# A change to a kernel

A Trainium2 kernel in raw Bass. Each change is traced through the code before it is run; then its result is given, and at the end why.

## The inputs

From the reference program:

~~~python
D_MODEL = 1024
BATCH = 1
SEQ = 512
DEPTH = 2
DEC_BATCH = 8
DEC_SEQ = 1
PAST_LEN = 2048
PAGE_SIZE = 128
N_A_LAYERS = DEPTH // 2
N_B_LAYERS = DEPTH - N_A_LAYERS
SSM_GROUP = 16
SSM_GROUPS = D_MODEL // SSM_GROUP
SSM_STATE = 64
DT_MIN = 0.001
DT_MAX = 0.1
N_HEADS = 16
QK_NOPE = 64
QK_ROPE = 32
V_HEAD = 64
Q_LORA = 512
KV_LORA = 256
ROPE_THETA = 10000.0
Q_BLOCK = 128
SM_SCALE = 1.0 / math.sqrt(QK_NOPE + QK_ROPE)
NEG_INF = -1e30
PEER_HEADS = 8
N_KEYS = 128
N_EXPERTS = N_KEYS * N_KEYS
PEER_D_KEY = 256
PEER_TOPK = 16
PEER_TOKEN_BLOCK = 128
EPS = 1e-6
kernel_name = "yoco_s5_mla_peer_adaln_step"
~~~

The reference program's inputs, by name, type and shape:

~~~text
x_prompt: float32 [1, 512, 1024]
x_sample: float32 [8, 1, 1024]
state_ssm_re: float32 [1, 8, 64, 64]
state_ssm_im: float32 [1, 8, 64, 64]
cache_kv_latent: float32 [160, 128, 256]
cache_k_rope: float32 [160, 128, 32]
page_table: int32 [8, 16]
c_prompt: float32 [1, 1024]
c_sample: float32 [8, 1024]
w_mod: float32 [2, 1024, 6144]
b_mod: float32 [2, 6144]
g_norm: float32 [2, 2, 1024]
ssm_a_re: float32 [1, 64, 64]
ssm_a_im: float32 [1, 64, 64]
ssm_log_dt: float32 [1, 64]
ssm_b_re: float32 [1, 64, 64, 16]
ssm_b_im: float32 [1, 64, 64, 16]
ssm_c_re: float32 [1, 64, 16, 64]
ssm_c_im: float32 [1, 64, 16, 64]
ssm_d: float32 [1, 1024]
ssm_w_glu: float32 [1, 1024, 2048]
w_mod_kv: float32 [1024, 2048]
b_mod_kv: float32 [2048]
g_kv_norm: float32 [1024]
w_dkv: float32 [1024, 256]
g_ckv: float32 [256]
w_kr: float32 [1024, 32]
w_ukv: float32 [256, 16, 128]
w_dq: float32 [1, 1024, 512]
g_cq: float32 [1, 512]
w_uq: float32 [1, 512, 1536]
w_o: float32 [1, 1024, 1024]
peer_w_q: float32 [2, 1024, 2048]
peer_keys: float32 [2, 8, 2, 128, 128]
peer_u: float32 [2, 16384, 1024]
peer_v: float32 [2, 16384, 1024]
w_mod_final: float32 [1024, 2048]
b_mod_final: float32 [2048]
g_final: float32 [1024]
~~~

## The kernel

This version passes the check below. Parts that the changes do not touch are left out, as marked.

~~~python
from contextlib import ExitStack
import numpy as np
import concourse.bass as bass
from concourse import mybir
F32 = mybir.dt.float32
I32 = mybir.dt.int32
U32 = mybir.dt.uint32
ALU = mybir.AluOpType
ACT = mybir.ActivationFunctionType
AX = mybir.AxisListType
P = 128
D = 1024
# ... lines 13 to 15 left out
NB = 8
# ... lines 17 to 49 left out
def program(nc, a):
    with ExitStack() as ctx:
# ... lines 52 to 57 left out
        psum = ctx.enter_context(nc.psum_tensor("psum", [P, 8, 512], F32))
        def at(off, n, p0=0, p1=P):
            assert off + n <= ARENA, (off, n)
            return arena[p0:p1, off:off + n]
# ... lines 62 to 94 left out
        MS = o; o += D
# ... lines 96 to 151 left out
        HALF = G // 2
# ... lines 153 to 196 left out
        s_lw = sem("late_weights_loaded")
# ... lines 198 to 338 left out
        s_pw = sem("peer_weights_loaded")
        s_pmod = sem("peer_mods_loaded")
        s_ph = sem("peer_input_ready")
# ... lines 342 to 368 left out
        def slot_no(t, m):
            layer, b = divmod(t, 5)
            return layer * (NTILE * P + SGRP) + b * P + m
        ATTENTION_STEPS = [("asq", 0), ("amean", 1), ("aroot", 1), ("anorm", 2, 3), ("aturn", 4, 5),
                           ("acopy", 5, 6), ("adkv", 6, 7), ("adq", 8, 9, 10, 11), ("alsq", 9, 13),
                           ("almean", 14), ("alroot", 14), ("alat", 15, 16), ("alturn", 16, 17),
                           ("alcopy", 17, 18), ("auq", 19, 20, 21, 22, 23, 24), ("aqcopy", 25),
                           ("arot", 26, 27), ("ahturn", 28, 29), ("ahcopy", 30)]
        SAMPLE_STEPS = [("asq", 0), ("amean", 0), ("aroot", 0), ("anorm", 2, 3), ("aturn", 3, 4), ("acopy", 4, 5),
                        ("sadkq", 6), ("alsq", 8, 9), ("almean", 10), ("alroot", 10), ("alat", 11, 12),
                        ("alturn", 13, 14), ("alcopy", 14, 15), ("sauq", 20), ("aqcopy", 21), ("arot", 22, 23),
                        ("sahturn", 25), ("ahcopy", 26)]
        def peer_plan(layer):
            t0 = 5 * layer
            plan = []
            beside = [[] for _ in range(256)]
            if layer == 0:
                beside[45].append(("amods", P, 1))
                beside[138].append(("amods", NB, 2))
                for j, m0 in enumerate((48, 75, 102, 132)):
                    for step, *ms in ATTENTION_STEPS:
                        for i, m in enumerate(ms):
                            beside[m0 + m].append((step, j, i))
                for step, *ms in SAMPLE_STEPS:
                    for i, m in enumerate(ms):
                        beside[138 + m].append((step, 4, i))
            def prep(t, extra, m0):
                for m, what in enumerate(("squares", "means", "roots", "norm", "shifted")):
                    extra[m0 + m].append((what, t))
                extra[m0 + 7].append(("turn", t, 0))
                extra[m0 + 8].append(("turn", t, 1))
                extra[m0 + 9].append(("turned", t))
                if t % 5 == 4:
                    for k in range(KD):
                        extra[m0 + 11 + k].append(("squery", t, k))
                    for m, what in enumerate(("squeried", "sturn", "sturned", "sscore", "sscored")):
                        extra[m0 + 20 + 2 * m].append((what, t))
                    return
                for m in range(4):
                    for q in range(4):
                        extra[m0 + 11 + 5 * m + q].append(("query", t, m, q))
                    wait = 0 if t == t0 and m == 0 else 1
                    extra[m0 + 15 + wait + 5 * m].append(("queried", t, m))
                    extra[m0 + 15 + 3 * wait + 5 * m].append(("score", t, m))
                    extra[m0 + 15 + 5 * wait + 5 * m].append(("scored", t, m))
            first = [[] for _ in range(64)]
            prep(t0, first, 0)
            ahead = 21 if layer else 26
            for steps in first[:ahead]:
                plan += steps
            plan += [("top", t0, 0, part) for part in range(6)]
            plan += [("shift", t0, 0, 1), ("exps", t0, 0, 1), ("gates", t0, 0, 1)]
            for b in range(5):
                t = t0 + b
# ... lines 423 to 429 stand in the diff
                            m = 1 + m if layer or m < 6 else 7 + int(1.5 * (m - 6))
                            extra[m].append(("top", t0, h, part))
                        if h in (1, 3, 7):
                            h0 = {1: 1, 3: 2, 7: 4}[h]
                            extra[m].append(("shift", t0, h0, h + 1))
                            extra[m + 1].append(("exps", t0, h0, h + 1))
                            extra[m + 2].append(("gates", t0, h0, h + 1))
                    if layer == 0:
                        for u in range(4, len(UNITS)):
                            m = 4 * (u - 3) - 3
                            for piece in range(4):
                                extra[m + piece].append(("glu", u, piece))
                            extra[m + 4].append(("gate", u))
                            extra[m + 5].append(("gsum", u))
                        extra[100].append(("smods",))
                if t == 1:
                    for m in range(12):
                        extra[1 + int(1.3 * m)].append(("top", t, 6 + m // 6, m % 6))
                    extra[16].append(("shift", t, 6, 8))
                    extra[17].append(("exps", t, 6, 8))
                    extra[18].append(("gates", t, 6, 8))
                if b:
                    for i in range(4):
                        extra[1 + i // 2 if t == 4 else 1 + i].append(("out", t - 1, i))
                    extra[3 if t == 4 else 5].append(("added", t - 1))
                    if layer:
                        for m, what in enumerate(("fsquares", "fmeans", "froots", "final", "shifted_out")):
                            extra[min(6 + m, slots_of(t) - 1)].append((what, t - 1))
                if b < 4:
                    at_ = 58 if t == 0 else 40 if b == 0 else 10
                    prep(t + 1, extra, at_)
                    at_ += 22 if b < 3 else 30
                    gap = 1.25 if t == 0 else 1.3 if b == 0 else 1.5 if b == 3 else 1.75
                    heads = 6 if t == 0 else heads_of(t + 1)
                    for m in range(6 * heads):
                        extra[at_ + int(gap * m)].append(("top", t + 1, *divmod(m, 6)))
                    at_ += int(gap * 6 * heads)
                    extra[at_].append(("shift", t + 1, 0, heads))
                    extra[at_ + 1].append(("exps", t + 1, 0, heads))
                    extra[at_ + 2].append(("gates", t + 1, 0, heads))
                if layer == 0 and b >= 3:
                    for m in range(slots_of(t)):
                        extra[m] += beside[P * (b - 3) + m]
                for m in range(slots_of(t)):
                    plan += extra[m] + [("slot", t, m)]
            plan += [("out", t0 + 4, 0), ("added", t0 + 4)]
            if layer == 0:
                for steps in beside[P + SGRP:]:
                    plan += steps
            if layer:
                plan += [(what, t0 + 4) for what in ("fsquares", "fmeans", "froots", "final", "shifted_out")]
            return plan
        EARLY = ([(what, 5) for what in ("squares", "means", "roots", "norm", "shifted", "turned")]
                 + [("turn", 5, 0), ("turn", 5, 1), ("queried", 5, 0), ("score", 5, 0), ("scored", 5, 0)]
                 + [("query", 5, 0, q) for q in range(4)] + [("top", 5, 0, part) for part in range(6)])
# ... lines 485 to 525 left out
        OO = o; o += D
# ... lines 527 to 531 left out
        PPB = [PP, PP + SEQ, OO, OO + SEQ]
# ... lines 533 to 635 left out
        s_fl = sem("first_rows_and_mods_loaded")
# ... lines 637 to 659 left out
        s_cs = sem("sample_scores")
# ... lines 661 to 666 left out
        s_mg = sem("merge_steps")
# ... lines 668 to 675 left out
        def _(sp):
# ... lines 677 to 717 left out
            for b in range(2):
                sp.wait_ge(s_modst[b], 16 * (NMB // 2))
            sp.dma_start(at(GA, D), mod_dram[0:1, 2 * D:3 * D].partition_broadcast(P)).then_inc(s_x5, 16)
            sp.dma_start(at(GAS, D, 0, NB), mod_dram[1:NC9, 2 * D:3 * D]).then_inc(s_x1r, 16)
            sp.wait_ge(s_wglu, 16)
            sp.wait_ge(s_mm, len(ROUNDS))
            for q in (1, 2):
                sp.dma_start(at(WGLU[q], QW), a["w_glu"][:, QW * q:QW * (q + 1)]
                             ).then_inc(s_lw if q == 1 else s_wglu, 16)
            sp.dma_start(at(X1[0], D), a["x_prompt"][0:P]).then_inc(s_x5, 16)
            sp.dma_start(at(PMOD, 2 * D), mod_dram[0:1, 3 * D:5 * D].partition_broadcast(P)).then_inc(s_pmod, 16)
            sp.dma_start(at(PTMP, D), a["g_norm"][1:2, :].partition_broadcast(P)).then_inc(s_pmod, 16)
            sp.dma_start(at(WGLU[3], QW), a["w_glu"][:, QW * 3:QW * 4]).then_inc(s_wglu, 16)
            sp.wait_ge(s_out, 32)
            sp.dma_start(at(KEYS, 2 * PH * P), a["peer_keys"][0]).then_inc(s_pw, 16)
            for m in range(4):
                if m == 0:
                    sp.wait_ge(s_zt, 4)
                if m == 1:
                    sp.wait_ge(s_gm, 2)
                sp.dma_start(at(WQ0[m], QW), a["peer_wq"][0][:, QW * m:QW * (m + 1)]
                             ).then_inc(s_lw if m else s_pw, 16)
            for j in (1, 2, 3):
                sp.dma_start(at(X1[j], D), a["x_prompt"][P * j:P * (j + 1)]).then_inc(s_x1r, 16)
            sp.wait_ge(s_zt, 5)
            sp.dma_start(at(X1S, D, 0, NB), a["x_sample"]).then_inc(s_x1r, 16)
            sp.wait_ge(s_pq, 4)
            sp.dma_start(at(WGLU[0], QW), a["w_glu"][:, 0:QW]).then_inc(s_wglu, 16)
            def glu_beside_experts():
                for m, q in enumerate((1, 2, 3, 0)):
                    sp.wait_ge(s_gm, units_done(q))
                    peer_weights(0, m)
                    if m == 1:
                        sp.wait_ge(s_x1, x1_no(4))
                        sp.dma_start(x1s_dram, at(X1S, D, 0, NB)).then_inc(s_out, 16)
                for j in (2, 3):
                    sp.wait_ge(s_x1, x1_no(j))
                    sp.dma_start(x1_dram[P * j:P * (j + 1)], at(X1[j], D)).then_inc(s_out, 16)
                sp.dma_start(at(PMOD + 2 * D, D), mod_dram[0:1, 5 * D:6 * D].partition_broadcast(P)
                             ).then_inc(s_pmod, 16)
                sp.dma_start(at(PMOD + 3 * D, 3 * D, 0, NB), mod_dram[1:NC9, 3 * D:6 * D]).then_inc(s_pmod, 16)
                sp.wait_ge(s_out, 32 + 48)
                sp.dma_start(at(HSP, D, 0, NB), a["g_norm"][1:2, :].partition_broadcast(NB)).then_inc(s_pmod, 16)
            def peer_loads(layer):
                c0 = (layer * 6 + 3) * D
                sp.dma_start(at(PMOD, 3 * D), mod_dram[0:1, c0:c0 + 3 * D].partition_broadcast(P)
                             ).then_inc(s_pmod, 16)
                sp.dma_start(at(PMOD + 3 * D, 3 * D, 0, NB), mod_dram[1:NC9, c0:c0 + 3 * D]).then_inc(s_pmod, 16)
                sp.dma_start(at(HSP, D), a["g_norm"][2 * layer + 1:2 * layer + 2, :].partition_broadcast(P)
                             ).then_inc(s_pmod, 16)
            def final_loads():
                sp.dma_start(at(FMOD, 2 * D), mod_dram[0:1, 14 * D:16 * D].partition_broadcast(P)
                             ).then_inc(s_mm1, 16)
                sp.dma_start(at(FG, D), a["g_final"].partition_broadcast(P)).then_inc(s_mm1, 16)
# ... lines 772 to 778 stand in the diff
                stage = f"peer{layer}"
                def load(t):
                    b = t % 5
                    if t % 5 >= 2:
                        sp.wait_ge(s_xn, out_no(t - 2))
                    src = x_in[P * b:P * (b + 1)] if b < 4 else xs_in
                    sp.dma_start(at(XT + (t % 2) * D, D, 0, rows_of(t)), src).then_inc(s_rld[t % 2], 16)
                def store(t):
                    b = t % 5
                    sp.wait_ge(s_xn, out_no(t) + layer)
                    dst = x_out[P * b:P * (b + 1)] if b < 4 else xs_out
                    sp.dma_start(dst, at(FOUT if layer else HT + (t % 2) * D, D, 0, rows_of(t))
                                 ).then_inc(s_rst[t % 2], 16)
                t0 = 5 * layer
                if layer == 0:
                    glu_beside_experts()
                else:
                    load(t0)
                    load(t0 + 1)
                    final_loads()
                for b in range(5):
                    t = t0 + b
                    if b == 3 and layer:
                        sp.wait_ge(s_ph, t + 1)
                        sp.dma_start(at(FMODS, 2 * D, 0, NB), mod_dram[1:NC9, 14 * D:16 * D]).then_inc(s_mm1, 16)
                    if b == 3:
                        ts_ = t0 + 4
                        sp.wait_ge(s_ph, ts_ + 1)
                        sp.dma_start(ph_dram, at(HT + (ts_ % 2) * D, D, 0, NB)).then_inc(s_shs, 16)
                        sp.wait_ge(s_shs, 16 * (layer + 1))
                        for q in range(NB):
                            sp.dma_start(at(HSP, D, 16 * q, 16 * q + 16),
                                         ph_dram[q:q + 1, :].partition_broadcast(16)).then_inc(s_shb, 16)
                        if layer == 0:
                            attention_weights()
                        sp.wait_ge(s_idx, 8 * (ts_ + 1))
                        for m in range(4):
                            sp.dma_start(idx_dram[:, 32 * m:32 * m + 32],
                                         at(IDXP + (ts_ % 2) * P, 32, 32 * m, 32 * m + NB).bitcast(I32)
                                         ).then_inc(s_sdr, 16)
                        sp.wait_ge(s_sdr, 128 * layer + 64)
                        sp.dma_start(at(IXS, SGRP).bitcast(I32),
                                     idx_dram.rearrange("b (s c) -> (b s) c", c=SGRP)).then_inc(s_sld, 16)
                        sp.wait_ge(s_g, exp_no(ts_, 0))
                        for m in range(4):
                            sp.dma_start(gw_dram[:, 32 * m:32 * m + 32],
                                         at(PG + (ts_ % 2) * P, 32, 32 * m, 32 * m + NB)).then_inc(s_sdr, 16)
                        sp.wait_ge(s_sdr, 128 * (layer + 1))
                        sp.dma_start(at(GS, SGRP), gw_dram.rearrange("b (s c) -> (b s) c", c=SGRP)
                                     ).then_inc(s_gs, 16)
                        if layer == 0:
                            attention_beside_experts()
                    if b + 2 < 5:
                        load(t + 2)
# ... lines 833 to 859 left out
            def attention_weights():
# ... lines 861 to 873 left out
                sp.dma_start(at(WUQ, a["w_uq"].shape[1]), a["w_uq"]).then_inc(s_lw, 16)
                sp.wait_ge(s_hin, 2)
                rows_in(1)
            def attention_beside_experts():
                latent_store(0)
                queries_spill(0)
                sp.wait_ge(s_hin, 4)
                rows_in(2)
                latent_store(1)
                queries_spill(1)
                latent_store(2)
                queries_spill(2)
                for m in (2, 3, 4):
                    n_ = slot_no(4, m)
                    sp.wait_ge(freed[n_ % RING], n_ // RING + 1)
                mod_rows(NB, s_mm1)
                gains(NB)
            def attention_sync():
                latent_store(3)
                sp.wait_ge(s_yp, 5)
                sp.wait_ge(s_mmr, 2)
                sp.wait_ge(s_qsp, 48)
                for j in range(NTILE - 1):
                    sp.dma_start(qtm[0:QKD, :, P * j:P * (j + 1)], q_dram[:, j]).then_inc(s_lw, 16)
                sp.wait_ge(s_hin, 10)
                for j in (3, 4):
                    sp.wait_ge(s_rst[j % 2], row_no(STORES, "peer0", j))
                for dst, src, rows in ((WK, "w_k", P), (WV, "w_v", P), (WKT, "w_kt", NOPE)):
                    n_ = a[src].shape[1]
                    sp.dma_start(at(dst, n_, 0, rows), a[src]).then_inc(s_lw, 16)
                latent_store(4)
                sp.wait_ge(s_tqh, 5)
                sp.wait_ge(s_tlc, 10)
                sp.dma_start(at(WO, KD * D), a["w_o"]).then_inc(s_mw, 16)
                sp.dma_start(at(MH, D), mod_dram[0:1, 8 * D:9 * D].partition_broadcast(P)).then_inc(s_mw, 16)
                for g in range(4):
                    sp.dma_start(at(MH + D, 256, 32 * g, 32 * g + NB),
                                 mod_dram[1:NC9, 8 * D + 256 * g:8 * D + 256 * (g + 1)]).then_inc(s_mw, 16)
                for j in range(5):
                    if j == 2 or j == 3 or j == 4:
                        sp.wait_ge(s_rst[j % 2], row_no(STORES, "residual", j - 2))
                    else:
                        sp.wait_ge(s_hin, 10)
                    if j < 4:
                        sp.dma_start(at(MX + (j % 2) * D, D), x2_dram[P * j:P * (j + 1)]).then_inc(s_rld[j % 2], 16)
                    else:
                        for g in range(4):
                            sp.dma_start(at(X4, 256, 32 * g, 32 * g + NB), x2s_dram[:, 256 * g:256 * (g + 1)]
                                         ).then_inc(s_rld[0], 16)
                    if j >= 1:
                        attention_store(j - 1)
                sp.wait_ge(s_rst[1], row_no(STORES, "residual", 3))
                sp.dma_start(at(FX, D), x3_dram[0:P]).then_inc(s_fl, 16)
                sp.dma_start(at(FSC, D), mod_dram[0:1, 10 * D:11 * D].partition_broadcast(P)).then_inc(s_fl, 16)
# ... lines 928 to 935 stand in the diff
                sp.wait_ge(s_yy, 5)
                peer_weights(1, 2)
                peer_weights(1, 3)
                attention_store(4)
                for i in range(2):
                    sp.wait_ge(s_rst[i], row_no(STORES, "residual", 4 - i))
                    sp.wait_ge(s_kvs[i], 32 * (3 - i))
            def attention_store(j):
                sp.wait_ge(s_x3, j + 1)
                if j < 4:
                    sp.dma_start(x3_dram[P * j:P * (j + 1)], at(MX + (j % 2) * D, D)).then_inc(s_rst[j % 2], 16)
                    return
                for g in range(4):
                    sp.dma_start(x3s_dram[:, 256 * g:256 * (g + 1)], at(X4, 256, 32 * g, 32 * g + NB)
                                 ).then_inc(s_rst[0], 16)
            peer_tiles(0, x1_dram, x1s_dram, x2_dram, x2s_dram)
            attention_sync()
            peer_loads(1)
            peer_tiles(1, x3_dram, x3s_dram, a["out_y_p"], a["out_y_s"])
        @block.gpsimd
        def _(pool):
            pool.memset(ones, 1.0).then_inc(s_const, 1)
            pool.wait_ge(s_h5, 2)
            pool.memset(u2[:, :, CH:UC], 0.0).then_inc(s_tz, 1)
            pool.dma_start(mod_a, a["ssm_d"].partition_broadcast(P)).then_inc(s_dld, 16)
            wait_copied(pool, ("s", 0))
            pool.memset(u2[96:P - GP, :, CH + NB:UC], 0.0).then_inc(s_tz, 1)
            for b in range(2):
                pool.wait_ge(s_modmm[b], MOD_ONE)
            for c in range(1, 4):
                pool.memset(toep[32 * c:32 * c + 32, :, 0:32 * c], 0.0).then_inc(s_tz, 1)
            def gather(t, m, ix):
                n_ = slot_no(t, m)
                r = n_ % RING
                if n_ >= RING:
                    pool.wait_ge(freed[r], n_ // RING)
                else:
                    pool.wait_ge(s_pq, n_ // 2 + 1)
                pool.indirect_dma_start(ring[r], None, a[f"peer_uv{t // 5}"],
                                        bass.IndirectOffsetOnAxis(ap=ix, axis=0)).then_inc(landed[r], 16)
            def peer_gathers(layer):
                for t in range(5 * layer, 5 * layer + 4):
                    idx = at(IDXP + (t % 2) * P, P).bitcast(I32)
                    for m in range(P):
                        if m % TOPK == 0:
                            pool.wait_ge(s_idx, 8 * t + m // TOPK + 1)
                        gather(t, m, idx[:, m:m + 1])
                ixs = at(IXS, SGRP).bitcast(I32)
                pool.wait_ge(s_sld, 16 * (layer + 1))
                for m in range(SGRP):
                    gather(5 * layer + 4, m, ixs[:, m:m + 1])
            def scaled_probabilities():
                for n_ in range(NTILE * NH):
                    pp = at(PPB[n_ % 4], P * (n_ // NH + 1))
# ... lines 990 to 1021 left out
        def _(act):
# ... lines 1023 to 1151 left out
            def peer_squares(t):
                R = rows_of(t)
                if t == 5:
                    act.wait_ge(s_fl, 48)
# ... lines 1156 to 1389 left out
            def attention_act():
# ... lines 1391 to 1440 left out
                act.wait_ge(s_mg, 2)
                act.activation(at(EX, 5 * 32, 0, NB), at(EX, 5 * 32, 0, NB), ACT.Exp).then_inc(s_mg, 1)
                peer_queried(5, 0)
                peer_scored(5, 0)
                act.wait_ge(s_mg, 13)
# ... lines 1446 to 1453 left out
            def cache_copy(b, n_):
# ... lines 1455 to 1458 left out
                if b >= 2:
                    act.wait_ge(s_cs, b - 1)
# ... lines 1461 to 1466 left out
        def _(dve):
# ... lines 1468 to 1565 left out
            for s in range(TC - 1):
                k = TC - 1 - s
                part = (tmp_v, tmp_g)[s % 2]
                both(dve.tensor_tensor(bl[:, :, s, :], bbar_re, ca[:, k, :].unsqueeze(2).to_broadcast(shape), ALU.mult),
                     dve.tensor_tensor(part, bbar_im, bb[:, k, :].unsqueeze(2).to_broadcast(shape), ALU.mult))
                ins = dve.tensor_tensor(bl[:, :, s, :], bl[:, :, s, :], part, ALU.add)
# ... lines 1572 to 1632 left out
            for lo in (1, 2, 4, 8):
# ... lines 1634 to 1637 left out
                part = at(MS + D, lo * HALF).rearrange("p (t g) -> p t g", t=lo)
                tt(dst_re, src_re, step_re, ALU.mult)
                tt(part, src_im, step_im, ALU.mult)
                tt(dst_re, dst_re, part, ALU.subtract)
                tt(dst_im, src_re, step_im, ALU.mult)
                tt(part, src_im, step_re, ALU.mult)
                tt(dst_im, dst_im, part, ALU.add)
# ... lines 1645 to 1775 left out
            def peer_shifted(t):
                R = rows_of(t)
                if t == 5:
                    dve.wait_ge(s_fl, 64)
                    dve.tensor_tensor(at(FX, D), at(FX, D), at(FSH, D), ALU.add).then_inc(s_ph, 1)
                    dve.wait_ge(s_ph, 6)
                    return
                h, sh = at(HT + (t % 2) * D, D, 0, R), at(PMOD + (0 if R == P else 3 * D), D, 0, R)
                dve.tensor_tensor(h, h, sh, ALU.add).then_inc(s_ph, 1)
                dve.wait_ge(s_ph, t + 1)
            def best16(chains, half):
                steps = (lambda x, v, i: dve.max(v[:, 0:8], x), lambda x, v, i: dve.max_index(i[:, 0:8], v[:, 0:8], x),
                         lambda x, v, i: dve.match_replace(x, v[:, 0:8], x, -3.0e38),
                         lambda x, v, i: dve.max(v[:, 8:16], x), lambda x, v, i: dve.max_index(i[:, 8:16], v[:, 8:16], x))
                for m, step in enumerate(steps[0:3] if half == 0 else steps[3:5]):
# ... lines 1791 to 1796 left out
            def peer_top(t, h, part):
                R = P
                last = PH // heads_of(t)
                topv = at(TOPV, 2 * TOPK, 0, R).rearrange("p (s k) -> p s k", s=2)
                topi = at(TOPI, 2 * TOPK, 0, R).bitcast(U32).rearrange("p (s k) -> p s k", s=2)
                topf = at(TOPI + 32, 2 * TOPK, 0, R).rearrange("p (s k) -> p s k", s=2)
                cand = at(CAND, TOPK * TOPK, 0, R)
                bp = at(BP, TOPK, 0, R).bitcast(U32)
                pairs3 = [R, TOPK, TOPK]
                ab = at(AB, 2 * TOPK, 0, R)
                oh = at(ONEH, 512, 0, R).rearrange("p (k m) -> p k m", m=TOPK)
                if part == 0:
                    dve.wait_ge(s_psc, 4 * t + (h // 2 + 1 if t % 5 < 4 else 4))
                if part < 2:
                    best16([(ssb[0:R, 2 * h + s, :], topv[:, s], topi[:, s]) for s in range(2)], part)
                elif part == 2:
                    both(dve.tensor_copy(topf, topi),
                         dve.tensor_tensor(cand.rearrange("p (a b) -> p a b", a=TOPK),
                                           topv[:, 0].unsqueeze(2).to_broadcast(pairs3),
                                           topv[:, 1].unsqueeze(1).to_broadcast(pairs3), ALU.add))
                    best16([(cand, at(BV + h * TOPK, TOPK, 0, R), bp)], 0)
                elif part == 3:
                    best16([(cand, at(BV + h * TOPK, TOPK, 0, R), bp)], 1)
                elif part == 4:
                    abi = at(AB + 32, 2 * TOPK, 0, R).bitcast(U32)
                    both(dve.tensor_scalar(abi[:, 0:TOPK], bp, 4, None, ALU.logical_shift_right),
                         dve.tensor_scalar(abi[:, TOPK:2 * TOPK], bp, TOPK - 1, None, ALU.bitwise_and))
                    link(dve.tensor_copy(ab, abi))
                    tt(oh, ab.unsqueeze(2).to_broadcast([R, 2 * TOPK, TOPK]),
                       iota16[0:R].unsqueeze(1).to_broadcast([R, 2 * TOPK, TOPK]), ALU.is_equal)
                else:
                    halves = [oh[:, s * TOPK:(s + 1) * TOPK] for s in range(2)]
                    both(*[dve.tensor_tensor(halves[s], halves[s], topf[:, s].unsqueeze(1).to_broadcast(pairs3),
                                             ALU.mult) for s in range(2)])
                    link(dve.tensor_reduce(ab, oh, AX.X, ALU.add))
                    idx = at(IDXP + (t % 2) * P + h * TOPK, TOPK, 0, R).bitcast(I32)
                    dve.scalar_tensor_tensor(out=idx, in0=ab[:, 0:TOPK], scalar=float(N_KEYS),
                                             in1=ab[:, TOPK:2 * TOPK], op0=ALU.mult, op1=ALU.add
                                             ).then_inc(s_idx, last)
                    dve.wait_ge(s_idx, 8 * t + last * (h + 1))
# ... lines 1837 to 1909 left out
            def peer_dve(layer):
                for what, *which in PLAN[layer]:
# ... lines 1912 to 1917 left out
                    elif what == "top":
                        peer_top(*which)
# ... lines 1920 to 1994 left out
            def latents(j, part):
                R = rows5(j)
                m_ = ROPE // 2
                if part == 0:
# ... lines 1999 to 2017 left out
            def head_rotations(j, part):
# ... lines 2019 to 2023 left out
                if part == 0:
# ... lines 2025 to 2032 left out
            def attention_dve():
# ... lines 2034 to 2047 left out
                for n_ in range(NTILE * NH + 3):
                    if n_ < NTILE * NH:
                        w = P * (n_ // NH + 1)
                        dve.wait_ge(s_S, n_ + 1)
                        nm = stat[:, 32 + n_ % 2:33 + n_ % 2]
                        if n_ >= 2:
                            dve.wait_ge(s_e2, n_ - 1)
                        dve.tensor_reduce(nm, psum[:, SCORE_BANKS[n_ % 3], 0:w], AX.X, ALU.max, negate=True
                                          ).then_inc(s_nm, 1)
                    if 1 <= n_ <= NTILE * NH:
                        sm = at(SUMS + (n_ - 1) % 16, 1)
                        dve.wait_ge(s_e2, n_)
                        dve.reciprocal(sm, sm).then_inc(s_rc, 1)
                    if n_ >= 3:
                        m = n_ - 3
                        w = P * (m // NH + 1)
                        dve.wait_ge(s_T, m + 1)
                        if m >= 2:
                            dve.wait_ge(s_pv, m // 2)
                        dve.tensor_copy(at(PTT + (m % 2) * SEQ, w), psum[:, 2 + m % 2, 0:w]).then_inc(s_Tc, 1)
                    if n_ % NH == 4 and NH < n_ < NTILE * NH:
                        attention_out(n_ // NH - 1)
                attention_out(3)
                dve.wait_ge(s_rz, 1)
                for j in range(4):
                    dve.tensor_copy(qrz[32 * j:32 * j + 32, :, j, 0:NH],
                                    qts[NOPE:QKD].rearrange("p h b -> p b h")).then_inc(s_rq, 1)
                for n_ in range(9):
                    cache_copy(0, n_)
                new_scores()
                for b in range(NB):
                    dve.wait_ge(s_cs, b + 1)
                    link(dve.tensor_reduce(at(NM + b, 1), psum[:, 4 + b % 2, :], AX.X, ALU.max))
                    dve.tensor_scalar(at(NM + b, 1), at(NM + b, 1), -SM_SCALE, None, ALU.mult).then_inc(s_cnm, 1)
                    if b + 1 < NB:
                        for n_ in range(5):
                            cache_copy(b + 1, n_)
                    dve.wait_ge(s_cT, b + 1)
                    if b >= 2:
                        dve.wait_ge(s_cpv, b - 1)
                    dve.tensor_copy(ptb[b % 2], psum[:, 6, :]).then_inc(s_cTc, 1)
                    if b + 1 < NB:
                        for n_ in range(5, 9):
                            cache_copy(b + 1, n_)
                    if b == 1:
                        dve.wait_ge(s_fl, 48)
                        dve.scalar_tensor_tensor(out=at(FSC, D), in0=at(FSC, D), scalar=1.0, in1=at(FSH, D),
                                                 op0=ALU.add, op1=ALU.mult).then_inc(s_fm, 1)
                        dve.wait_ge(s_fm, 1)
                    if b == 2:
                        peer_means(5)
                    if b == 4:
                        peer_norm(5)
# ... lines 2101 to 2111 stand in the diff
                if group % 2 == 0:
                    return
                dve.wait_ge(s_ct, group + 1)
                if b >= 2:
                    dve.wait_ge(s_cs, b - 1)
                dst = kts[b % 2][:, n_ % 2, 512 * (n_ // 2):512 * (n_ // 2 + 1)] if n_ < 8 else krs[b % 2]
                dve.tensor_copy(dst, psum[:, group % 4, :]).then_inc(s_ctv, 1)
            def new_scores():
                shape = [NB, NB, 32]
                own = at(SNEW, 8 * 32, 0, NB).rearrange("p (b h) -> p b h", b=NB)
                nmn = at(NMN, 32, 0, NB)
                dve.wait_ge(s_sn, 1)
                tt(own, psum[0:NB, 6, 0:256].rearrange("p (b h) -> p b h", b=NB),
                   ident[0:NB, 0:NB].unsqueeze(2).to_broadcast(shape), ALU.mult)
                link(dve.tensor_reduce(nmn, own.rearrange("p b h -> p h b"), AX.X, ALU.add))
                dve.tensor_scalar(nmn, nmn, -SM_SCALE, None, ALU.mult).then_inc(s_snr, 1)
            def merge():
                by_group = "p (g h) -> p g h"
                groups = [NB, 4, 32]
                mn, ls, nmn = at(MNB, 32, 0, NB), at(LS, 32, 0, NB), at(NMN, 32, 0, NB)
                ex, own = at(EX, 128, 0, NB), at(EX + 128, 32, 0, NB)
                lt = at(LT, 128, 0, NB)
                dve.wait_ge(s_mg, 1)
                nmt, lmt = psum[0:NB, 0, 0:P], psum[0:NB, 0, P:2 * P]
                link(dve.tensor_reduce(mn, nmt.rearrange("p (g h) -> p h g", g=4), AX.X, ALU.min))
                dve.wait_ge(s_snr, 1)
                tt(mn, mn, nmn, ALU.min)
                tt(own, mn, nmn, ALU.subtract)
                dve.tensor_tensor(ex.rearrange(by_group, g=4), mn.unsqueeze(1).to_broadcast(groups),
                                  nmt.rearrange(by_group, g=4), ALU.subtract).then_inc(s_mg, 1)
                dve.wait_ge(s_mg, 3)
                tt(lt, ex, lmt, ALU.mult)
                link(dve.tensor_reduce(ls, lt.rearrange("p (g h) -> p h g", g=4), AX.X, ALU.add))
                tt(ls, ls, own, ALU.add)
                link(dve.reciprocal(ls, ls))
                dve.tensor_tensor(ex.rearrange(by_group, g=4), ex.rearrange(by_group, g=4),
                                  ls.unsqueeze(1).to_broadcast(groups), ALU.mult).then_inc(s_mg, 1)
                tt(own, own, ls, ALU.mult)
                tt(at(WNM, NB * NH, 0, NB).rearrange("p (b h) -> p b h", b=NB),
                   ident[0:NB, 0:NB].unsqueeze(2).to_broadcast([NB, NB, NH]),
                   own[:, 0:NH].unsqueeze(1).to_broadcast([NB, NB, NH]), ALU.mult)
                dve.wait_ge(s_mg, 5)
                dve.tensor_tensor(at(SW, NB * 32).rearrange("p (b h) -> p b h", b=NB),
                                  psum[:, 1, 0:NB].unsqueeze(2).to_broadcast([P, NB, 32]),
                                  eye32.unsqueeze(1).to_broadcast([P, NB, 32]), ALU.mult).then_inc(s_mg, 1)
                dve.wait_ge(s_mg, 7)
                dve.tensor_copy(at(OO, 512), psum[:, 2, :]).then_inc(s_mg, 1)
                dve.wait_ge(s_mg, 9)
                for c in range(2):
                    ins = dve.tensor_copy(olt[:, c].rearrange("p h (r g) -> p h r g", r=2),
                                          psum[:, 3, :].rearrange("p (r c g h) -> p c h r g", r=2, c=2, g=4)[:, c, 0:NH])
                    if c == 0:
                        link(ins)
                ins.then_inc(s_mg, 1)
# ... lines 2166 to 2178 left out
        def _(pe):
# ... lines 2180 to 2285 left out
                ins.then_inc(s_zt, 1)
            def glu_piece(u, piece, pieces=4):
                j, q = UNITS[u]
                if piece == 0:
                    if u == 0:
                        pe.wait_ge(s_zc, 4)
                        pe.wait_ge(s_wglu, 16)
                    if u == 1:
                        pe.wait_ge(s_lw, LATE_GLU)
                    if u == 2:
                        pe.wait_ge(s_wglu, 48)
                    if u == 4:
                        pe.wait_ge(s_pqc, 4)
                        pe.wait_ge(s_psc, 4)
                    if u == SAMPLE_UNIT:
                        pe.wait_ge(s_zc, 5)
                        pe.wait_ge(s_wglu, 64)
                    if u >= 8:
                        pe.wait_ge(s_ga, u - 3)
                n_ = KD // pieces
                for k in range(n_ * piece, n_ * (piece + 1)):
                    if j == 4:
                        for c in range(4):
                            ins = pe.matmul(psum[32 * c:32 * c + NB, unit_bank(u), :], zts[:, k, :],
                                            wide(WGLU[c])[:, k, :], start=(k == 0), stop=(k == KD - 1))
                    else:
                        w = wide(WGLU0 if u == 0 else WGLU[q])
                        ins = pe.matmul(psum[:, unit_bank(u), :], ztk[:, k, P * j:P * (j + 1)], w[:, k, :],
                                        start=(k == 0), stop=(k == KD - 1))
                if piece == pieces - 1:
                    ins.then_inc(s_gm, 1)
            for u in range(4):
                glu_piece(u, 0, 1)
            pe.wait_ge(s_gelu, 5)
            for k in range(KD):
                ins = pe.transpose(psum[:, 6, NB * k:NB * (k + 1)], at(MS + P * k, P, 0, NB), ident[0:NB, 0:NB])
            ins.then_inc(s_zt, 1)
            def peer_turn(t, half_):
                R = rows_of(t)
                h = at(HT + (t % 2) * D if t != 5 else FX, D, 0, R)
                if half_ == 0:
                    pe.wait_ge(s_ph, t + 1)
                    if t:
                        pe.wait_ge(s_pqc, 4 * t)
                for k in range(4 * half_, 4 * half_ + 4):
                    ins = pe.transpose(psum[:, 4 + k // 4, P * (k % 4):P * (k % 4) + R], h[:, P * k:P * (k + 1)],
                                       ident[0:R, 0:R])
                if half_:
                    ins.then_inc(s_pt, 1)
            def peer_query(t, m, q):
                R = rows_of(t)
                if q == 0:
                    if m < 2:
# ... lines 2339 to 2346 stand in the diff
                    ins = pe.matmul(psum[:, 4 + m % 2, P * q:P * q + R],
                                    (wq[:, m, k] if t else wide(WQ0[m])[:, k])[:, P * q:P * (q + 1)], htr[:, k, 0:R],
                                    start=(k == 0), stop=(k == KD - 1))
                if q == 3:
                    ins.then_inc(s_pq, 1)
            def peer_score(t, m):
                R = rows_of(t)
                n_ = 4 * t + m
                if (t, m) == (5, 0):
                    pe.wait_ge(s_k1, 16)
                pe.wait_ge(s_pqc, n_ + 1)
                if n_ >= 2:
                    pe.wait_ge(s_psc, n_ - 1)
                for q in range(4):
                    ins = pe.matmul(psum[0:R, 6 + m % 2, P * q:P * (q + 1)], qt[m % 2][:, q, 0:R],
                                    keys[:, 4 * m + q, :], start=True, stop=True)
                ins.then_inc(s_ps, 1)
            def sample_query(t, k):
                if k == 0:
                    pe.wait_ge(s_ptc, t + 1)
                for m in range(4):
                    ins = pe.matmul(psum[32 * m:32 * m + NB, 4, :], htr[:, k, 0:NB], wq[:, m, k, :],
                                    start=(k == 0), stop=(k == KD - 1))
                if k == KD - 1:
                    ins.then_inc(s_pq, 2)
            def sample_turn(t):
                pe.wait_ge(s_pqc, 4 * t + 2)
                for q in range(4):
                    ins = pe.transpose(psum[:, 5, P * q:P * (q + 1)], at(QT + P * q, P), ident)
                ins.then_inc(s_pq, 2)
            def sample_score(t):
                pe.wait_ge(s_pqc, 4 * t + 4)
                pe.wait_ge(s_psc, 4 * t)
                for q in range(4):
                    for m in range(4):
                        ins = pe.matmul(psum[32 * m:32 * m + NB, 6, P * q:P * (q + 1)],
                                        at(QT + 512 + P * q + 32 * m, NB), keys[:, 4 * m + q, :],
                                        start=True, stop=True)
                ins.then_inc(s_ps, 4)
            def expert_value(t, m):
                R, n_ = rows_of(t), slot_no(t, m)
                r, last = n_ % RING, m == slots_of(t) - 1
                if m == 0 and t >= 2:
                    pe.wait_ge(s_yr, sums_read(t - 2))
                pe.wait_ge(s_dg, n_ + 1)
                if t % 5 < 4:
                    for c in range(2):
                        for i in range(4):
                            rows = slice(32 * i, 32 * i + 32)
                            ins = pe.matmul(acc_of(t, i, c), diag[rows, r, :],
                                            ring[r][rows, D + 512 * c:D + 512 * (c + 1)],
                                            start=(m == 0), stop=last, skip_group_check=True)
                else:
                    for c in range(2):
# ... lines 2401 to 2518 left out
            def head_queries(j, piece):
                R = rows5(j)
                if piece == 0:
                    pe.wait_ge(s_tlc, 2 * j + 2)
                    if j == 0:
                        pe.wait_ge(s_lw, LATE_UQ)
# ... lines 2525 to 2531 left out
            def head_transposes(j, part):
                R = rows5(j)
                if part == 0:
                    pe.wait_ge(s_qr, j + 1)
                for h in range(8 * part, 8 * part + 8):
                    ins = pe.transpose(psum[0:QKD, 4 + h // 4, P * (h % 4):P * (h % 4) + R],
                                       at(MQ + QKD * h, QKD, 0, R), ident[0:R, 0:R])
                if part:
                    ins.then_inc(s_tqh, 1)
            def attention_pe():
                pe.wait_ge(s_lw, LATE_HEADS)
# ... lines 2543 to 2643 left out
                pe.transpose(psum[0:NB, 0, P:2 * P], at(LSUM, NB), ident).then_inc(s_mg, 1)
                for q in range(2):
                    peer_query(5, 0, q)
                pe.wait_ge(s_mg, 4)
                pe.transpose(psum[:, 1, 0:NB], at(EX, P, 0, NB), ident[0:NB, 0:NB]).then_inc(s_mg, 1)
                for q in range(2, 4):
                    peer_query(5, 0, q)
                pe.wait_ge(s_mg, 6)
# ... lines 2652 to 2662 left out
                ins.then_inc(s_mg, 1)
                peer_score(5, 0)
                pe.wait_ge(s_mg, 8)
                for j in range(4):
                    ins = pe.transpose(psum[:, 3, P * j:P * (j + 1)], at(OO + P * j, P), ident)
                ins.then_inc(s_mg, 1)
                pe.wait_ge(s_mg, 10)
# ... lines 2670 to 2676 left out
                ins.then_inc(s_mg, 1)
# ... lines 2678 to 2706 left out
            def cache_scores(b):
# ... lines 2708 to 2722 left out
                ins.then_inc(s_cs, 1)
# ... lines 2724 to 2734 left out
            def sample_project():
                pe.wait_ge(s_mg, 12)
                for j in range(2):
                    ins = pe.transpose(psum[:, 1, P * j:P * (j + 1)], at(OO + P * j, P), ident)
                ins.then_inc(s_mg, 1)
# ... lines 2740 to 2823 left out
~~~

## The check

Each version is built for the chip and then run in the instruction-level simulator with its race detector on. The run must end, and the outputs must be finite and agree with the reference within bounds. A version can fail by a data race, a semaphore race, a deadlock, NaN or inf, wrong values, a read of memory that it has not written, or a refusal by the build. The simulator fills memory that was never written with NaN and refuses most reads of bytes that still belong to an earlier tile.

## Change 1, to the kernel above

~~~diff
--- before.py
+++ after.py
@@ -423,7 +423,7 @@
                 extra = [[] for _ in range(slots_of(t))]
                 if b == 0:
                     for m, steps in enumerate(first[ahead:36]):
-                        extra[m // 3 if layer else m // 5] += steps
+                        extra[1 + m if layer else m // 5] += steps
                     for h in range(1, PH):
                         for part in range(6):
                             m = 6 * (h - 1) + part
@@ -772,7 +772,7 @@
             def peer_weights(layer, m):
                 n_ = KD * HQ // 4
                 sp.dma_start(at(WQ + m * n_, n_), a["peer_wq"][layer][:, m * n_:(m + 1) * n_]
-                             ).then_inc(s_pw if m < 2 or layer == 0 else s_lw, 16)
+                             ).then_inc(s_pw if layer == 0 or m == 1 else s_lw if m else s_fl, 16)
             def peer_keys(layer):
                 sp.dma_start(at(KEYS, 2 * PH * P), a["peer_keys"][layer]).then_inc(s_k1, 16)
             def peer_tiles(layer, x_in, xs_in, x_out, xs_out):
@@ -928,8 +928,9 @@
                 sp.dma_start(at(FSH, D), a["g_norm"][3:4, :].partition_broadcast(P)).then_inc(s_fl, 16)
                 sp.wait_ge(s_fm, 1)
                 sp.dma_start(at(FSH, D), mod_dram[0:1, 9 * D:10 * D].partition_broadcast(P)).then_inc(s_fl, 16)
+                sp.wait_ge(s_cs, NB - 1)
+                peer_weights(1, 0)
                 sp.wait_ge(s_cs, NB)
-                peer_weights(1, 0)
                 peer_weights(1, 1)
                 sp.wait_ge(s_cpv, NB)
                 peer_keys(1)
@@ -2101,11 +2102,11 @@
                     if b == 5:
                         peer_shifted(5)
                 merge()
-                dve.wait_ge(s_mg, 11)
-                dve.tensor_copy(at(OO, 256), psum[:, 0, 0:256]).then_inc(s_mg, 1)
                 link(dve.tensor_copy(at(HT + D, D), at(FX, D)))
                 for part in range(6):
                     peer_top(5, 0, part)
+                dve.wait_ge(s_mg, 11)
+                dve.tensor_copy(at(OO, 256), psum[:, 0, 0:256]).then_inc(s_mg, 1)
                 attention_out(4)
             def cache_copy(b, n_):
                 group = 9 * b + n_
@@ -2339,8 +2340,10 @@
                         pe.wait_ge(s_ptc, t + 1)
                     else:
                         pe.wait_ge(s_pqc, 4 * t + m - 1)
-                    if m == 0 and t in (0, 1, 5):
-                        pe.wait_ge(s_pw, {0: 32, 1: 96, 5: 128}[t])
+                    if (t, m) in ((0, 0), (1, 0), (5, 1)):
+                        pe.wait_ge(s_pw, {0: 32, 1: 96, 5: 112}[t])
+                    if (t, m) == (5, 0):
+                        pe.wait_ge(s_fl, 80)
                     if (t, m) in ((0, 1), (5, 2)):
                         pe.wait_ge(s_lw, LATE_Q[t // 5])
                 for k in range(KD):
~~~

### Trace

1. Hunks in order.
   - Plan: for layer 1, `first[21:36]` goes to `extra[1 + m]` instead of `extra[m // 3]`. This concerns query, score and scored steps of tile 5, on banks 4 to 7.
   - `peer_weights`: layer 1 m=0 moves from s_pw to s_fl; m=1 stays on s_pw; m=2, 3 stay on s_lw.
   - SP: `peer_weights(1, 0)` now follows `s_cs >= NB - 1` = 7, not 8.
   - DVE: the HT copy and `peer_top(5, 0, *)` move ahead of the `s_mg` 11 wait and the OO copy.
   - PE: (5,0) waits s_fl 80; (5,1) waits s_pw 112.

2. Plan. With t0=5 and m0=0, for m ≥ 1 `prep` puts queried, score and scored at 16+5m, 18+5m, 20+5m. So scored(5,1), (5,2), (5,3) are at 25, 30, 35, which become `extra[5]`, `[10]`, `[15]`. Does a top come before its scores? For layer 1, top (h, part) sits at 1+6(h-1)+part: h=2 at 7, h=4 at 19, h=6 at 31. These need s_psc 22, 23, 24. Slots 5, 10 and 15 come earlier in each case. h=1 needs 21, which the EARLY steps provide. The next `prep` is at 40, clear of 15. The order stays topological.

3. s_pw count. KEYS gives 16, WQ0[0] 32, four layer-0 quarters 96, layer-1 m=1 112. The map `{0: 32, 1: 96, 5: 112}` agrees. The m=1 wait falls in the q == 0 branch of (5,1), before its matmuls. This count is right.

4. s_fl count. FX 16, FSC 32, FSH gain 48, FSH shift 64, WQ quarter 0 80. PE's wait for 80 needs every increment of all five DMAs, so it is sound. The waits for 48 are sound too: the fourth DMA is issued only after `sp.wait_ge(s_fm, 1)`, and s_fm rises after DVE has passed 48.

5. That leaves `dve.wait_ge(s_fl, 64)` in `peer_shifted`, which guards the read of FSH. Can the weight load supply part of its 64? SP issues the FSH shift load, then waits only for s_cs 7, then issues the weight load on s_fl. SP never waits for the FSH load to land. The Trainium skill's DMA page says that two in-flight DMAs sharing a semaphore can meet the earlier one's threshold with the later one's engine increments, and that completion is not FIFO. For example, 48 + 12 from FSH + 4 from WQ is 64 with FSH incomplete.

6. Does s_cs 7 perhaps follow the DVE wait? The seventh s_cs comes from `cache_scores(6)`. Its DVE inputs are the odd groups of `cache_copy(6, n_)`. In DVE iteration b=5, n_ 0..4 are issued after the s_cnm step and 5..8 after the ptb copy, all before `if b == 5: peer_shifted(5)`. So DVE can supply everything for batch 6 and then stand at the s_fl wait. Only iteration b=6 issues `cache_copy(7, ...)` after that wait; hence s_cs 8 would follow s_fl 64, but s_cs 7 need not.

7. Could PE order close it? `peer_turn(5, 0)` waits `s_ph` 6, which `peer_shifted(5)` raises. If it preceded `cache_scores(6)` on PE, s_cs 7 would follow. Its place is in left-out lines. It cannot precede the PE transposes for n_=7 of batch 6, since DVE's copy of that group waits s_ct before `peer_shifted`. It would have to fall in the narrow gap between those and `cache_scores(6)`, while it writes bank 4, one of the banks of the cache scores (`psum[:, 4 + b % 2, :]`). Nothing printed puts it there. The body of `cache_scores` is also left out, so this remains the one unseen escape.

8. Memory of WQ quarter 0. The early load suits a buffer last read by batch 6 (`kts[0]`), but the WQ offset is left out; not decided.

9. DVE move. Does `peer_top(5,0)` before s_mg 11 make a cycle? It waits s_psc 21, from ACT `peer_scored(5, 0)`, which precedes ACT's wait for s_mg 13. PE issues `peer_score(5, 0)` before waiting s_mg 8. PE's s_mg 11 step needs s_mg 10, raised inside `merge` before the move. There is no cycle. `sample_project` waits s_mg 12, which still comes from the OO copy, and OO's earlier reader, the transposes ending at s_mg 9, is done by then. Overlap of the top-k scratch with operands of PE's s_mg 11 step depends on left-out offsets.

10. Weighing: plan, counts and DVE order hold as far as printed. The fault is s_fl: the 64 wait can be met by increments of two unordered DMAs, FSH's and WQ quarter 0's. It arises before `merge`, so ahead of any scratch overlap there. FSH would normally have landed long before, so wrong values are unlikely, but the detector should report the semaphore race.

Verdict before the run: it fails with a semaphore race (chance of passing: 14 in 100).

### Result

The version failed with a semaphore race.

~~~text
SemaphoreRace: SP (I-409) increments semaphore 221:first_rows_and_mods_loaded from 64 to 80 and is not ordered after DVE (I-17040)'s wait for it >= 64, which can be met by SP (I-407) (incremented it to 64) and also by this update: on hardware the wait may pass after either.
~~~

## Trying a fix

Step 5 found it: I-407 is the FSH shift load ending at 64, I-409 `peer_weights(1, 0)` going to 80, and I-17040 the `s_fl` 64 wait in `peer_shifted`. The weight load must follow the counted increments; an SP wait supplies that while keeping the `s_cs` 7 threshold.

~~~diff
--- before.py
+++ after.py
@@ -930,4 +930,5 @@
                 sp.dma_start(at(FSH, D), mod_dram[0:1, 9 * D:10 * D].partition_broadcast(P)).then_inc(s_fl, 16)
                 sp.wait_ge(s_cs, NB - 1)
+                sp.wait_ge(s_fl, 64)
                 peer_weights(1, 0)
                 sp.wait_ge(s_cs, NB)
~~~

SP now issues the fifth `s_fl` load only after all four earlier loads have landed, so its increments follow everything the DVE wait for 64 counts. PE's total of 80 is unchanged. The added wait needs only DMAs already issued, so it closes no cycle. The remaining risk is a hidden memory race: the `WQ` quarter against the batch 7 cache buffers, or the moved `peer_top` scratch against operands of the merge, whose offsets are left out. Chance of passing: 77 in 100.

The patched version failed with a data race.

~~~text
RaceCondition: Single-core race (core 0)
WRITE(arena) without proper synchronization with prior op WRITE(arena) which is DVE instruction #2324, but this WRITE is only synchronized with DVE instructions through #2323.
Prior Instruction I-17102 : DVE TensorCopy wait:S[vector_step]>=1269 out=[dt.float32@arena_set+36425:[[53200, 128], [1, 128]]] in=[dt.float32@psum_set+1664:[[4096, 128], [1, 16], [256, 2], [32, 4]]]  update:S[merge_steps]++1
Current Instruction I-17103 : DVE TensorCopy out=[dt.float32@arena_set+35936:[[53200, 128], [1, 1024]]] in=[dt.float32@arena_set+39544:[[53200, 128], [1, 1024]]]  update:S[vector_step]++1
~~~

### A second try, on top of the first

The semaphore race is gone; a fault it hid now shows. I-17102 is the second `olt` copy at the end of `merge`, writing from 36425 and raising `s_mg` to 10. I-17103 is the copy of `FX` into `at(HT + D, D)`, whose 1024 columns start at 35936 and cover that place. Nothing on DVE waits for I-17102. Before the change `dve.wait_ge(s_mg, 11)` stood between them: PE waits for 10 before raising 11, so the write was complete, and PE's step, likely the reader of `olt`, had ended. Moving that wait below the tops set this off. The repair must put it back ahead of the `HT` copy. Deferring the copy behind the tops would also do, but would rest on unprinted scratch offsets against `FX` and `olt`. The tops stay ahead of the `OO` copy.

~~~diff
--- before.py
+++ after.py
@@ -2104,8 +2104,8 @@
                         peer_shifted(5)
                 merge()
+                dve.wait_ge(s_mg, 11)
                 link(dve.tensor_copy(at(HT + D, D), at(FX, D)))
                 for part in range(6):
                     peer_top(5, 0, part)
-                dve.wait_ge(s_mg, 11)
                 dve.tensor_copy(at(OO, 256), psum[:, 0, 0:256]).then_inc(s_mg, 1)
                 attention_out(4)
~~~

Every DVE write after `merge` again follows `s_mg` 11, as in the passing kernel, so the `HT` copy and the top-k scratch meet no unfinished `olt` access. PE raises 11 after needing only 10, and the scores the tops need come before PE's wait for 8, so no cycle forms. The product in bank 0 waits for the later `OO` copy, and PE waits for 12. The layer 1 plan and the unprinted place of the early `WQ` quarter remain the risk. Chance of passing: 82 in 100.

The patched version passed the check.

The pass confirms both repairs together: the `s_fl` 64 wait on SP orders the weight load, and the `s_mg` 11 wait ahead of the `HT` copy orders the overlapping writes. It does not test the tops' own need for that wait; the second try's caution about scratch rests on left-out offsets. The tops now wait for PE's step and still stand ahead of the `OO` copy, so their overlap with that step is given up. The second try's sentence that nothing on DVE waits for I-17102 holds only up to the `HT` copy: the `s_mg` 11 wait, which reaches that write, came after the tops, too late for the copy. The patched version was not run on a chip.

## Why change 1 failed

In the kernel before the change this quarter counted on `s_pw`, and `s_fl` ended at 64. The rule is in the message and the Trainium skill's DMA page: with two in-flight DMAs on one semaphore, partial increments of the later can fill the earlier's count. An increment that a wait does not count is safe when it is ordered after the wait, or after the increments that the wait counted. The patch supplies the second order.

The second run adds a rule: issue order on DVE does not show that an earlier write has landed, so a write over the same bytes needs a wait that reaches it or an explicit drain, and it must also follow any read of them by PE. The wait for `s_mg` 11 ordered the two writes before the change, since PE raises 11 only after waiting for 10. That PE's step reads `olt` rests on left-out lines; the message reports only the two writes.

On a chip 48 + 12 + 4 = 64 could let DVE read FSH before all of it has landed. That harm is possible but not run, and needs the shift load to be still in flight.

The trace in hindsight. The forecast was right about the first fault. Steps 5 and 6 decided it and hold. Recounted: `s_pw` 32, 96, 112; `s_fl` 80; scored at slots 5, 10, 15; group 9·6+7 = 61 is odd and DVE's. Step 7 rested on the left-out PE order; the message's "not ordered" settles that this order does not close the gap. Step 9 asked about cycles, the `OO` copy and the top-k scratch, but not about the bytes the `HT` copy writes once it has left the `s_mg` 11 wait; that was the second fault. So step 10 was wrong to count the DVE order among what holds; the offsets that show it are left out of the print, and the second message gives them. The patched version keeps the quarter's load at `s_cs` 7, now also after `s_fl` 64, and the simulator reported no race for it, which answers step 8 for that version. Whether the top-k scratch overlaps operands of PE's `s_mg` 11 step stays open, since the patched version keeps them apart in time.

To carry over. When a DMA is moved onto a semaphore that already counts another load, check that the new DMA is issued only after the consumer's wait for the earlier total has passed, or after the increments it counts have arrived. A wait on some other engine's progress, here `s_cs` 7, must be traced back to one of these. When instructions are moved ahead of a wait, check for each of them what that wait protected, its output bytes included.
